# A change to a kernel

A Trainium2 kernel in Tile. Each change is traced through the code before it is run; then its result is given, and at the end why.

## The inputs

From the reference program:

~~~python
D_MODEL = 2048
BATCH = 1
SEQ = 256
DEPTH = 1
CONV_WIDTH = D_MODEL // 2
CONV_K = 3
HEAD_DIM = 128
ATTN_WIDTH = D_MODEL // 2
N_HEADS = ATTN_WIDTH // HEAD_DIM
D_FF = 4 * D_MODEL
BLOCK_Q = 128
EPS = 1e-6
SPLIT_SIZES = (CONV_WIDTH, CONV_WIDTH, CONV_WIDTH,
               ATTN_WIDTH, ATTN_WIDTH, ATTN_WIDTH,
               N_HEADS, D_MODEL, D_MODEL)
IN_COLS = sum(SPLIT_SIZES)
SPLIT_POINTS = tuple(int(v) for v in np.cumsum(SPLIT_SIZES)[:-1])
MIX_WIDTH = D_MODEL
ATTN_WIDTH_2 = MIX_WIDTH // 2
ATTN_HEADS = ATTN_WIDTH_2 // HEAD_DIM
POOL_WIDTH = MIX_WIDTH - ATTN_WIDTH_2
POOL_WINDOWS = (2, 4, 8, 16)
POOL_GROUPS = len(POOL_WINDOWS)
POOL_GROUP_WIDTH = POOL_WIDTH // POOL_GROUPS
IN_WIDTH = 3 * ATTN_WIDTH_2 + POOL_WIDTH
MOBA_BLOCK = 256
MOBA_TOPK = 3
Q_CHUNK = 64
REL_BUCKETS = 32
REL_MAX_DIST = 1024
D_FF_2 = 256 * ((8 * D_MODEL // 3 + 255) // 256)
CONV_WIDTH_2 = 3
NEG = -1e30
_drawn_inputs = setup_inputs
def setup_inputs(seed=0):
    out = dict(first_inputs(seed))
    for name, value in second_inputs(seed + 1).items():
        if name != "x":
            out[name + "_2"] = value
    return out
def setup_inputs(seed=0):
    import zlib
    import numpy as np
    out = dict(_drawn_inputs(seed))
    spreads = {}
    factors = {'b_gate': 8.0,
     'g_mlp': 3.001,
     'attn_norm_g_2': 4.535,
     'q_norm_g_2': 8.0,
     'k_norm_g_2': 8.0,
     'ffn_norm_g_2': 4.358,
     'conv_b_2': 8.0}
    for name, (base, spread) in spreads.items():
        noise = np.random.default_rng([zlib.crc32(name.encode()), seed]).standard_normal(out[name].shape)
        drawn = base * np.exp(spread * noise) if base else spread * noise
        out[name] = __import__('jax').numpy.asarray(drawn.astype(out[name].dtype))
    for name, factor in factors.items():
        out[name] = (out[name] * factor).astype(out[name].dtype)
    return out
~~~

## The kernel

This version passes the check below. Parts that the changes do not touch are left out, as marked.

~~~python
import heapq
import math
from contextlib import ExitStack
import numpy as np
import concourse.bass as bass
import concourse.tile as tile
from concourse import mybir
from concourse._compat import with_exitstack
F32 = mybir.dt.float32
F32R = mybir.dt.float32r
AF = mybir.ActivationFunctionType
OP = mybir.AluOpType
AX = mybir.AxisListType
PSUM = bass.MemoryType.PSUM
DRAM = bass.MemoryType.DRAM
P = 128
T = 256
TB = T // P
D = 2048
NH = 8
W1 = 1024
FF1 = 8192
FF2 = 5632
EPS = 1e-6
NEG = -1e30
CW = 512
MAXCOL = 384
C_IDENT, C_TRI, C_MASK, C_OH, C_MG = 0, 128, 256, 384, 768
C_ALL = C_MG + 4 * 384
def shape_constants():
    c = np.zeros((P, C_ALL), np.float32)
    i = np.arange(P)
    c[:, C_IDENT:C_IDENT + P] = np.eye(P)
    c[:, C_TRI:C_TRI + P] = i[:, None] <= i[None, :]
    c[:, C_MASK:C_MASK + P] = np.where(i[None, :] <= i[:, None], 0.0, NEG)
    n = np.maximum(np.arange(T), 16).astype(np.float32)
    steps = np.log(n / np.float32(16)) / np.float32(math.log(64)) * np.float32(16)
    bucket = np.where(np.arange(T) < 16, np.arange(T), np.minimum(16 + steps.astype(np.int32), 31))
    for m in range(383):
        dist = 255 - m
        if dist >= 0:
            c[bucket[dist], C_OH + m] = 1.0
        else:
            c[32, C_OH + m] = NEG
    s, t = np.arange(T)[:, None], np.arange(T)[None, :]
    for g, w in enumerate((2, 4, 8, 16)):
        mean = np.where((s <= t) & (s > t - w), 1.0 / np.minimum(t + 1, w), 0.0) - (s == t)
        c[:, C_MG + g * 384:C_MG + g * 384 + 256] = mean[:P]
        c[:, C_MG + g * 384 + 256:C_MG + (g + 1) * 384] = mean[P:, P:]
    return c
@with_exitstack
def tile_two_blocks(
    ctx: ExitStack, tc: tile.TileContext,
    x, g_mix, w_in, b_f, b_gate, conv_w, w_conv_out, w_attn_out, w_mix_out, g_mlp, w_ff1, w_ff2,
    g_final, attn_norm_g_2, w_in_2, q_norm_g_2, k_norm_g_2, rel_bias_2, pool_w_2, pool_scale_2,
    w_out_2, ffn_norm_g_2, w_up_2, conv_w_2, conv_b_2, w_down_2, cst, out,
):
    nc = tc.nc
    V, S, TE = nc.vector, nc.scalar, nc.tensor
    def pool(name, bufs, space=None):
        kw = {"space": space} if space else {}
        return ctx.enter_context(tc.tile_pool(name=name, bufs=bufs, **kw))
    const = pool("const", 1)
    raw_p = pool("raw", 4)
    wh_p = pool("wh", 4)
    wl_p = pool("wl", 4)
    k_p = pool("kk", 11)
    z_p = pool("z", 4)
    s_p = pool("s", 2)
    pt_p = pool("pt", 3)
    bg_p = pool("bg", 2)
    st_p = pool("st", 4)
    dr_p = pool("dr", 1, DRAM)
    acc_p = pool("acc", 2, PSUM)
    tr_p = pool("tr", 4, PSUM)
    ctx.enter_context(tc.manual_schedule())
    tasks, seq, now, ready = [], [0], [0], set()
# ... lines 78 to 94 stand in the diff
    gm_rows = const.tile([16, P], F32, name="gm_rows")
    nc.scalar.dma_start(cc, cst[:, 0:384])
    nc.sync.dma_start(xs[0], xr[:, :, 0:CW])
    nc.scalar.dma_start(gm_rows, g_mix[0].rearrange("(b c) -> b c", c=P))
    ident = cc[:, C_IDENT:C_IDENT + P]
    tri = cc[:, C_TRI:C_TRI + P]
    mask = cc[:, C_MASK:C_MASK + P]
    chunks, before = [], {}
    def add_chunk(w, row0s, c0, ncol, acts, evac):
        chunks.append((w, row0s, c0, ncol, acts, evac))
    K = {}
    def kt_tile(key):
        K[key] = k_p.tile([P, 2, 4, T], F32R, tag="k", name="k_" + key.replace(" ", "_"))
        return K[key]
# ... lines 109 to 146 stand in the diff
            S.activation(junk, xs[n][:, tb, :], AF.Square, accum_out=part[:, tb, n:n + 1])
    def rstd_of(part, name):
        tot = st_p.tile([P, 2], F32, tag="tot", name="tot")
        V.tensor_reduce(tot, part, AX.X, OP.add)
        y = const.tile([P, 2], F32, name=name)
        rstd(y, tot, D, 2)
        return y
    def part_tile(name):
        return const.tile([P, TB, 4], F32, name=name)
    R = {}
# ... lines 157 to 164 stand in the diff
        TE.transpose(p[:, 0, 0:16], gm_rows, ident[0:16, 0:16])
        V.tensor_copy(gm, p[:, 0, 0:16])
    vcol = const.tile([P, 10, 16], F32, name="vcol")
    VEC = {"g_mlp": 0, "g_final": 1, "attn_g": 2, "ffn_g": 3, "cw0": 4, "cw1": 5, "cw2": 6, "ps": 7, "qn": 8, "kn": 9}
    def col(name, i):
        return vcol[:, VEC[name], i:i + 1]
    ccol = const.tile([P, 4, 88], F32, name="ccol")
    gfa = const.tile([P, 16], F32, name="gfa")
    bfb = const.tile([P, NH], F32, name="bfb")
    def load_vectors():
        rows = k_p.tile([16, 10, P], F32, tag="k", name="vrows")
        V.memset(rows, 0.0)
        for name, ap in (("g_mlp", g_mlp), ("g_final", g_final), ("attn_g", attn_norm_g_2), ("ffn_g", ffn_norm_g_2)):
            ap = ap if name == "g_final" else ap[0]
            nc.gpsimd.dma_start(rows[:, VEC[name], :], ap.rearrange("(b c) -> b c", c=P))
        nc.gpsimd.dma_start(rows[0:8, 4:7, :], conv_w[0].rearrange("j (b c) -> b j c", c=P))
        nc.gpsimd.dma_start(rows[0:8, 7, :], pool_scale_2[0].rearrange("(b c) -> b c", c=P))
        nc.gpsimd.dma_start(rows[0:1, 8, :], q_norm_g_2)
        nc.gpsimd.dma_start(rows[0:1, 9, :], k_norm_g_2)
        nc.gpsimd.dma_start(bfb, bass.AP(tensor=b_f.tensor, offset=b_f.offset, ap=[[0, P], [1, NH]]))
        def task():
            p = tr_p.tile([P, 512], F32, tag="tr", name="p_v")
            for i in range(10):
                TE.transpose(p[:, i * 16:(i + 1) * 16], rows[:, i, :], ident[0:16, 0:16])
            V.tensor_copy(vcol, p[:, 0:160].rearrange("p (a b) -> p a b", b=16))
            V.tensor_scalar(vcol[:, VEC["qn"], 0:1], vcol[:, VEC["qn"], 0:1], P ** -0.5, None, op0=OP.mult)
            V.tensor_tensor(out=gfa, in0=vcol[:, VEC["g_final"], :], in1=vcol[:, VEC["attn_g"], :], op=OP.mult)
        later(8, task, "vcol")
    def load_conv_vectors():
        rows = z_p.tile([88, 4, P], F32, tag="z", name="crows")
        nc.gpsimd.dma_start(rows[:, 0:3, :], conv_w_2[0].rearrange("j (b c) -> b j c", c=P))
        nc.gpsimd.dma_start(rows[:, 3, :], conv_b_2[0].rearrange("(b c) -> b c", c=P))
        def task():
            p = tr_p.tile([P, 512], F32, tag="tr", name="p_v")
            for i in range(4):
                TE.transpose(p[:, i * 88:(i + 1) * 88], rows[:, i, :], ident[0:88, 0:88])
# ... lines 201 to 258 stand in the diff
    lf = const.tile([P, TB, NH], F32, name="lf")
    def evac_v(i):
        def evac(acc):
            if i == 0:
                AT[1, "v"] = k_p.tile([P, TB, W1], F32, tag="k", name="k_v")
            v = AT[1, "v"]
            c0, c1 = i * 344, min(i * 344 + 344, W1)
            for tb in range(TB):
                S.activation(v[:, tb, c0:c1], acc[:, tb, 0:c1 - c0], AF.Copy, scale=R["r1"][:, tb:tb + 1])
            if i == 2:
                forget(acc[:, :, 336:344])
        return evac
    def forget(lg):
        a = st_p.tile([P, TB, NH], F32, tag="lfa", name="lfa")
        for tb in range(TB):
            V.scalar_tensor_tensor(out=lf[:, tb, :], in0=lg[:, tb, :], scalar=R["r1"][:, tb:tb + 1], in1=bfb,
                                   op0=OP.mult, op1=OP.add)
        m = st_p.tile([P, TB, NH], F32, tag="lfm", name="lfm")
        V.tensor_scalar(m, lf, 0.0, None, op0=OP.min)
        V.scalar_tensor_tensor(out=a, in0=m, scalar=2.0, in1=lf, op0=OP.mult, op1=OP.subtract)
        S.activation(a, a, AF.Exp)
        S.activation(a, a, AF.Ln, bias=1.0)
        V.tensor_tensor(out=lf, in0=m, in1=a, op=OP.subtract)
        later(3, cumulated)
    def cumulated():
        p = tr_p.tile([P, 512], F32, tag="tr", name="p_c")
        ones = const.tile([P, P], F32, name="ones")
        V.memset(ones, 1.0)
        TE.matmul(p[:, 0:8], tri, lf[:, 0, :], start=True, stop=True)
        TE.matmul(p[:, 8:16], ones, lf[:, 0, :], start=True, stop=False)
        TE.matmul(p[:, 8:16], tri, lf[:, 1, :], start=False, stop=True)
        c = const.tile([P, TB, NH], F32, name="c")
        V.tensor_copy(c, p[:, 0:16].rearrange("p (a b) -> p a b", b=NH))
        AT["c"] = c
        q = tr_p.tile([P, 512], F32, tag="tr", name="p_c")
        TE.matmul(q[0:8, 0:P], lf[:, 0, :], tri, start=True, stop=True)
        TE.matmul(q[0:8, P:T], lf[:, 0, :], ones, start=True, stop=False)
        TE.matmul(q[0:8, P:T], lf[:, 1, :], tri, start=False, stop=True)
        cn = s_p.tile([NH, T], F32, tag="s", name="cn")
        S.mul(cn, q[0:8, 0:T], -1.0)
        cd = dr_p.tile([NH, T], F32, name="cd")
        nc.gpsimd.dma_start(cd, cn)
        for half in range(2):
            nb = k_p.tile([P, 4, MAXCOL], F32, tag="k", name="k_nb")
            o = cd.offset + half * 4 * T
            nc.gpsimd.dma_start(nb[:, :, 0:P], bass.AP(tensor=cd.tensor, offset=o, ap=[[0, P], [T, 4], [1, P]]))
            nc.gpsimd.dma_start(nb[:, :, P:MAXCOL], bass.AP(tensor=cd.tensor, offset=o, ap=[[0, P], [T, 4], [1, T]]))
            for c0 in (0, T):
                V.tensor_tensor(out=nb[:, :, c0:c0 + P], in0=nb[:, :, c0:c0 + P],
                                in1=mask[:, None, :].to_broadcast([P, 4, P]), op=OP.add)
            AT[1, "nb", half] = nb
    def evac_scaled(rname, then, mult=None):
        def evac(acc):
            z = z_p.tile([P, TB, CW], F32, tag="z", name="z")
            for tb in range(TB):
                S.activation(z[:, tb, :], acc[:, tb, :], AF.Copy, scale=R[rname][:, tb:tb + 1])
            then(z)
# ... lines 316 to 330 stand in the diff
        def evac(acc):
            z = CV["cc", half]
            for tb in range(TB):
                V.scalar_tensor_tensor(out=z[:, tb, :], in0=acc[:, tb, :], scalar=R["r1"][:, tb:tb + 1],
                                       in1=z[:, tb, :], op0=OP.mult, op1=OP.mult)
# ... lines 336 to 364 stand in the diff
    def bcast_row(ap1d, c0, n):
        t = bg_p.tile([P, CW], F32, tag="bg", name="bg")
        nc.gpsimd.dma_start(t[:, 0:n], bass.AP(tensor=ap1d.tensor, offset=ap1d.offset + c0, ap=[[0, P], [1, n]]))
        return t
    def evac_gate(which, n):
        def evac(acc):
            z = z_p.tile([P, TB, CW], F32, tag="z", name="z_g")
            b = GT.pop(("b", which, n))
            for tb in range(TB):
                V.scalar_tensor_tensor(out=z[:, tb, :], in0=acc[:, tb, :], scalar=R["r1"][:, tb:tb + 1], in1=b,
                                       op0=OP.mult, op1=OP.add)
            S.activation(z, z, AF.Sigmoid)
            GT[which, n] = z
        return evac
    def evac_co(n):
        def evac(acc):
            z = GT["c", n]
            V.tensor_tensor(out=z, in0=z, in1=acc, op=OP.mult)
        return evac
    def evac_ao(n):
        def evac(acc):
# ... lines 386 to 392 stand in the diff
            V.tensor_tensor(out=xs[n], in0=xs[n], in1=acc, op=OP.add)
            if then:
                then(n)
        return evac
    def next_acts(name, gfn, part, rname):
        def then(n):
            if n == 0:
                need("vcol")
            to_acts(name, n, gfn(), 2)
            squares(part, n)
            if n == 3:
                R[rname] = rstd_of(part, rname)
        return then
    def evac_ff(key):
        def evac(acc):
# ... lines 408 to 415 stand in the diff
        to_acts("i", n, gfa, 2)
        squares(part2, n)
        if n == 3:
            R["rf"] = rstd_of(part2, "rf")
            for m in range(4):
                later(5 + m, lambda m=m: final_norm(m))
    def final_norm(m):
        b = bcast_row(g_final, m * CW, CW)
        for tb in range(TB):
            V.scalar_tensor_tensor(out=xs[m][:, tb, :], in0=xs[m][:, tb, :], scalar=R["rf"][:, tb:tb + 1], in1=b,
                                   op0=OP.mult, op1=OP.mult)
        squares(part3, m)
        if m == 3:
            y = rstd_of(part3, "r3")
            V.tensor_tensor(out=y, in0=y, in1=R["rf"], op=OP.mult)
# ... lines 431 to 459 stand in the diff
        nc.gpsimd.dma_start(oh, cst[0:33, C_OH:C_OH + 384])
        rb = const.tile([33, NH], F32, name="rb")
        V.memset(rb[32:33, :], 1.0)
        nc.gpsimd.dma_start(rb[0:32, :], rel_bias_2.rearrange("h b -> b h"))
        def task():
            p = tr_p.tile([P, 512], F32, tag="tr", name="p_b")
            TE.matmul(p[0:8, 0:384], rb, oh, start=True, stop=True)
            e = s_p.tile([NH, 384], F32, tag="s", name="e")
            V.tensor_copy(e, p[0:8, 0:384])
            ed = dr_p.tile([NH, P * CW], F32, name="ed")
            nc.gpsimd.dma_start(bass.AP(tensor=ed.tensor, offset=ed.offset, ap=[[P * CW, NH], [CW + 1, P], [1, 383]]),
                                e[:, None, 0:383].to_broadcast([NH, P, 383]))
            AT["ed"] = ed
        later(8, task, "ed")
    def rel_bias_tiles():
        ed = AT["ed"]
        for half in range(2):
            nb = k_p.tile([P, 4, MAXCOL], F32, tag="k", name="k_nb")
            o = ed.offset + half * 4 * P * CW + 127
            for c0, o, n in ((0, o + P, P), (P, o, T)):
                nc.gpsimd.dma_start(nb[:, :, c0:c0 + n],
                                    bass.AP(tensor=ed.tensor, offset=o, ap=[[CW, P], [P * CW, 4], [1, n]]))
            AT[2, "nb", half] = nb
    def v2_done(half):
        def evac(acc):
            need("r3")
            if half == 0:
                AT[2, "v"] = k_p.tile([P, TB, W1], F32, tag="k", name="k_v")
            v = AT[2, "v"]
            for tb in range(TB):
                S.activation(v[:, tb, half * CW:(half + 1) * CW], acc[:, tb, :], AF.Copy, scale=R["r3"][:, tb:tb + 1])
        return evac
    PW = {}
    def load_pool(half):
        raw = raw_p.tile([P, 2, 2, T], F32, tag="raw", name="raw_pw")
        nc.sync.dma_start(raw, pool_w_2[0, 2 * half:2 * half + 2].rearrange("g (k p) c -> p g k c", p=P))
        mg = z_p.tile([P, 2, 384], F32, tag="z", name="mg")
        c0 = C_MG + 2 * half * 384
        nc.gpsimd.dma_start(mg, cst[:, c0:c0 + 768].rearrange("p (g c) -> p g c", c=384))
        PW["mg"], PW["raw"] = mg, raw
    def p2_done(half):
        def then(z):
            mg, raw = PW["mg"], PW["raw"]
            def mix(gg):
                p = tr_p.tile([P, 2, T], F32, tag="tr", name="p_t")
                for j in range(2):
# ... lines 506 to 518 stand in the diff
                        n = 0
                        for kt in range(2):
                            for a, b in ((wh, 0), (wh, 1), (wl, 0)):
                                TE.matmul(p[:, co, :], a[:, gg, kt, co * P:(co + 1) * P], k[:, b, 2 * gg + kt, :],
# ... lines 523 to 532 stand in the diff
        def then(z):
# ... lines 534 to 553 stand in the diff
    for i in range(3):
        add_chunk(wi, G4, 5120 + i * 344, 344, hT("h"), evac_v(i))
    for half in range(2):
        add_chunk(wi, G4, 3072 + half * CW, CW, hT("h"), evac_scaled("r1q", q1_done(half)))
        add_chunk(wi, G4, 4096 + half * CW, CW, hT("h"), evac_scaled("r1", k1_done(half)))
    for half in range(2):
        def keep_cc(z, half=half):
            CV["cc", half] = z
        add_chunk(wi, G4, 1024 + half * CW, CW, hT("h"), evac_scaled("r1", keep_cc))
        add_chunk(wi, G4, 2048 + half * CW, CW, hT("h"), evac_u(half))
        add_chunk(wi, G4, half * CW, CW, hT("h"), evac_scaled("r1", cb_done(half)))
    def load_bias(which, n):
        GT["b", which, n] = bcast_row(b_gate[0], (0 if which == "c" else D) + n * CW, CW)
    for n in range(4):
        before[len(chunks)] = lambda n=n: load_bias("c", n)
        add_chunk(wi, G4, 6152 + n * CW, CW, hT("h"), evac_gate("c", n))
        before[len(chunks)] = lambda n=n: load_bias("a", n)
        add_chunk(wi, G4, 8200 + n * CW, CW, hT("h"), evac_gate("a", n))
        add_chunk(w_conv_out[0], G4[:2], n * CW, CW, ["cy0", "cy1"], evac_co(n))
        add_chunk(w_attn_out[0], G4[:2], n * CW, CW, ["1a0", "1a1"], evac_ao(n))
    part1 = part_tile("part1")
    before[len(chunks)] = load_conv_vectors
    for n in range(4):
        add_chunk(w_mix_out[0], G4, n * CW, CW, hT("mg"),
                  evac_add(n, next_acts("f", lambda: vcol[:, VEC["g_mlp"], :], part1, "r2")))
    for blk in range(4):
        for i in range(4):
            j = 4 * blk + i
            add_chunk(w_ff1[0], G4, j * CW, CW, hT("f"), evac_ff(f"u{j}"))
        for n in range(4):
            add_chunk(w_ff2[0], [(4 * blk + i) * CW for i in range(4)], n * CW, CW, [f"u{4 * blk + i}" for i in range(4)],
                      evac_add(n, close_block if blk == 3 else None))
    wi2 = w_in_2[0]
    for half in range(2):
        if half == 0:
            before[len(chunks) + 1] = lambda: (need("r3"), need("ed"))
        add_chunk(wi2, G4, 2 * W1 + half * CW, CW, hT("i"), v2_done(half))
    for half in range(2):
        add_chunk(wi2, G4, half * CW, CW, hT("i"), evac_scaled("r3", q2_done(half)))
        add_chunk(wi2, G4, W1 + half * CW, CW, hT("i"), evac_scaled("r3", k2_done(half)))
    for half in range(2):
        before[len(chunks)] = lambda half=half: load_pool(half)
        add_chunk(wi2, G4, 3 * W1 + half * CW, CW, hT("i"), evac_scaled("r3", p2_done(half)))
    part4 = part_tile("part4")
    for n in range(4):
        add_chunk(w_out_2[0], [1024, 1536, 0, 512], n * CW, CW, ["m0", "m1", "2a0", "2a1"],
                  evac_add(n, next_acts("g", lambda: vcol[:, VEC["ffn_g"], :], part4, "r4")))
    outr = out[0].rearrange("(b p) d -> p b d", p=P)
    def store(n):
        nc.sync.dma_start(outr[:, :, n * CW:(n + 1) * CW], xs[n])
    j = 0
    for cnt in (4, 4, 3):
        js = list(range(j, j + cnt))
        j += cnt
        for jj in js:
            add_chunk(w_up_2[0], G4, jj * CW, CW, hT("g"), evac_scaled("r4", evac_up("g", jj, f"d{jj}")))
            add_chunk(w_up_2[0], G4, FF2 + jj * CW, CW, hT("g"), evac_scaled("r4", evac_up("v", jj, f"d{jj}")))
        for n in range(4):
            add_chunk(w_down_2[0], [jj * CW for jj in js], n * CW, CW, [f"d{jj}" for jj in js],
                      evac_add(n, store if j == 11 else None))
    wtiles = []
    for ci, (w, rows, c0, ncol, acts, evac) in enumerate(chunks):
        for gi, r0 in enumerate(rows):
            wtiles.append((ci, w, r0, c0, ncol, acts[gi], gi == 0, gi == len(rows) - 1, evac))
    units = [(ti, u) for ti in range(len(wtiles)) for u in range(2)]
    raws, split = {}, {}
    AHEAD, SPLIT_AHEAD = 4, 3
    def fetch(ti):
        _, w, r0, c0, ncol, *_ = wtiles[ti]
        raw = raw_p.tile([P, 4, CW], F32, tag="raw", name="raw")
        nc.sync.dma_start(raw[:, :, 0:ncol], w[r0:r0 + CW, c0:c0 + ncol].rearrange("(k p) c -> p k c", p=P))
        raws[ti] = raw
    def split_unit(ui):
        ti, u = units[ui]
        ncol = wtiles[ti][4]
        raw = raws[ti][:, 2 * u:2 * u + 2, 0:ncol]
        wh = wh_p.tile([P, 2, CW], F32R, tag="wh", name="wh")
        wl = wl_p.tile([P, 2, CW], F32R, tag="wl", name="wl")
        S.copy(wh[:, :, 0:ncol], raw)
        V.tensor_tensor(out=wl[:, :, 0:ncol], in0=raw, in1=wh[:, :, 0:ncol].bitcast(F32), op=OP.subtract)
        split[ui] = (wh, wl)
# ... lines 635 to 637 left out
    for n in range(1, 4):
        nc.sync.dma_start(xs[n], xr[:, :, n * CW:(n + 1) * CW])
# ... lines 640 to 644 left out
    need("h0 3")
# ... lines 646 to 649 left out
    V.tensor_scalar(r1q, R["r1"], P ** -0.5, None, op0=OP.mult)
# ... lines 651 to 656 left out
    for ui, (ti, u) in enumerate(units):
        ci, w, r0, c0, ncol, act, first, last, evac = wtiles[ti]
# ... lines 659 to 662 left out
        if first and u == 0:
            acc = acc_p.tile([P, TB, CW], F32, tag="acc", name="acc")
            if ci in before:
                before[ci]()
        wh, wl = split.pop(ui)
        for kk in range(2):
            kt = 2 * u + kk
            need(f"{act} {kt}")
            k = K[act]
            for tb in range(TB):
                xh, xl = (k[:, i, kt, tb * P:(tb + 1) * P] for i in range(2))
                o = acc[:, tb, 0:ncol]
                st, sp = first and kt == 0, last and kt == 3
                TE.matmul(o, xh, wh[:, kk, 0:ncol], start=st, stop=False)
                TE.matmul(o, xh, wl[:, kk, 0:ncol], start=False, stop=False)
                TE.matmul(o, xl, wh[:, kk, 0:ncol], start=False, stop=sp)
            now[0] += 1
            if not (last and kt == 3):
                run_due()
        if last and u == 1:
            evac(acc)
            run_due()
# ... lines 685 to 687 left out
def kernel(**inputs):
# ... lines 689 to 697 left out
    args.append(nc.dram_tensor("out_0_dram", (1, T, D), F32, kind="ExternalOutput").ap())
# ... lines 699 to 702 left out
~~~

## The check

Each version is built for the chip and then run in the instruction-level simulator with its race detector on. The run must end, and the outputs must be finite and agree with the reference within bounds. A version can fail by a data race, a semaphore race, a deadlock, NaN or inf, wrong values, a read of memory that it has not written, or a refusal by the build. The simulator fills memory that was never written with NaN and refuses most reads of bytes that still belong to an earlier tile. Tile gives a tile its slot at its first write; tiles of one tag take their slots in the order in which the code first writes them, while other ready work may be reordered; a deadlock over slots is found when the kernel is built.

## Change 1, to the kernel above

~~~diff
--- before.py
+++ after.py
@@ -78,17 +78,21 @@
     def later(delay, fn, *keys):
         seq[0] += 1
         heapq.heappush(tasks, (now[0] + delay, seq[0], fn, keys))
+    def chain(delay, stages, *keys, gap=1):
+        for i, fn in enumerate(stages):
+            later(delay + i * gap, fn, *(keys if i == len(stages) - 1 else ()))
     def run_one():
         _, _, fn, keys = heapq.heappop(tasks)
         fn()
         ready.update(keys)
-    def run_due(most=2):
+    def run_due(most=3):
         while tasks and most and tasks[0][0] <= now[0]:
             run_one()
             most -= 1
-    def need(key):
-        while key not in ready:
-            run_one()
+    def need(*keys):
+        for key in keys:
+            while key not in ready:
+                run_one()
     xs = [const.tile([P, TB, CW], F32, name=f"x{n}") for n in range(4)]
     xr = x[0].rearrange("(b p) d -> p b d", p=P)
     cc = const.tile([P, 384], F32, name="cc")
@@ -109,38 +113,49 @@
     def split_out(key, j, n, p, scales=None):
         if key not in K:
             kt_tile(key)
-        k = K[key]
-        if scales is None:
-            S.copy(k[:, 0, j:j + n, :], p)
-            V.tensor_tensor(out=k[:, 1, j:j + n, :], in0=p, in1=k[:, 0, j:j + n, :].bitcast(F32), op=OP.subtract)
-            return
-        for i in range(n):
-            S.activation(k[:, 0, j + i, :], p[:, i, :], AF.Copy, scale=scales[i])
-            V.scalar_tensor_tensor(out=k[:, 1, j + i, :], in0=p[:, i, :], scalar=scales[i],
-                                   in1=k[:, 0, j + i, :].bitcast(F32), op0=OP.mult, op1=OP.subtract)
-    def transposed(z, use, delay, keys=(), gap=1):
-        def task(b):
+        hi, lo = (K[key][:, h, j:j + n, :] for h in range(2))
+        def to_hi():
+            if scales is None:
+                S.copy(hi, p)
+            else:
+                for i in range(n):
+                    S.activation(hi[:, i, :], p[:, i, :], AF.Copy, scale=scales[i])
+        def to_lo():
+            if scales is None:
+                V.tensor_tensor(out=lo, in0=p, in1=hi.bitcast(F32), op=OP.subtract)
+            else:
+                for i in range(n):
+                    V.scalar_tensor_tensor(out=lo[:, i, :], in0=p[:, i, :], scalar=scales[i],
+                                           in1=hi[:, i, :].bitcast(F32), op0=OP.mult, op1=OP.subtract)
+        return [to_hi, to_lo]
+    def transposed(z, use, delay, keys=(), gap=1, lag=1, step=1):
+        def task(b, mine):
             p = tr_p.tile([P, 2, T], F32, tag="tr", name="p_t")
             for j in range(2):
                 for tb in range(TB):
                     TE.transpose(p[:, j, tb * P:(tb + 1) * P], z[:, tb, (2 * b + j) * P:(2 * b + j + 1) * P], ident)
-            use(b, p)
+            chain(lag, use(b, p), *mine, gap=step)
         for b in range(2):
-            mine = [k for i, k in enumerate(keys) if i // 2 == b]
-            later(delay + gap * b, lambda b=b: task(b), *mine)
+            later(delay + gap * b, lambda b=b: task(b, keys[2 * b:2 * b + 2]))
     def group_keys(key):
         return [f"{key} {j}" for j in range(4)]
     ehalf = const.tile([P, 8], F32, name="ehalf")
     V.memset(ehalf, -0.5)
-    def rstd(y, total, width, n):
+    def rstd(*a):
+        for step in rstd_steps(*a):
+            step()
+    def rstd_steps(y, total, width, n):
         v = st_p.tile([P, 8], F32, tag="sv", name="sv")[:, :n]
         t = st_p.tile([P, 8], F32, tag="stt", name="stt")[:, :n]
-        V.tensor_scalar(v, total, 1.0 / width, EPS, op0=OP.mult, op1=OP.add)
-        nc.gpsimd.tensor_tensor(out=y, in0=v, in1=ehalf[:, :n], op=OP.pow)
-        V.tensor_tensor(out=t, in0=y, in1=y, op=OP.mult)
-        V.tensor_tensor(out=t, in0=t, in1=v, op=OP.mult)
-        V.tensor_scalar(t, t, -0.5, 1.5, op0=OP.mult, op1=OP.add)
-        V.tensor_tensor(out=y, in0=y, in1=t, op=OP.mult)
+        def first():
+            V.tensor_scalar(v, total, 1.0 / width, EPS, op0=OP.mult, op1=OP.add)
+            nc.gpsimd.tensor_tensor(out=y, in0=v, in1=ehalf[:, :n], op=OP.pow)
+        def newton():
+            V.tensor_tensor(out=t, in0=y, in1=y, op=OP.mult)
+            V.tensor_tensor(out=t, in0=t, in1=v, op=OP.mult)
+            V.tensor_scalar(t, t, -0.5, 1.5, op0=OP.mult, op1=OP.add)
+            V.tensor_tensor(out=y, in0=y, in1=t, op=OP.mult)
+        return first, newton
     def squares(part, n):
         for tb in range(TB):
             junk = s_p.tile([P, CW], F32, tag="junk", name="junk", bufs=1)
@@ -157,8 +172,8 @@
     def to_acts(name, n, gcol, delay):
         key = f"{name}{n}"
         def use(b, p):
-            split_out(key, 2 * b, 2, p, [gcol[:, 4 * n + 2 * b + i:4 * n + 2 * b + i + 1] for i in range(2)])
-        transposed(xs[n], use, delay, group_keys(key))
+            return split_out(key, 2 * b, 2, p, [gcol[:, 4 * n + 2 * b + i:4 * n + 2 * b + i + 1] for i in range(2)])
+        transposed(xs[n], use, delay, group_keys(key), lag=0, step=0)
     gm = const.tile([P, 16], F32, name="gm")
     def gm_cols():
         p = tr_p.tile([P, 2, T], F32, tag="tr", name="p_t")
@@ -201,58 +216,59 @@
             V.tensor_copy(ccol, p[:, 0:352].rearrange("p (a b) -> p a b", b=88))
         later(8, task, "ccol")
     AT = {}
-    def head_scores(blk, h, key):
+    def head_task(blk, h, delay):
         half, hh = divmod(h, 4)
-        qk = AT[blk, "qk", half]
-        nb = AT[blk, "nb", half]
-        s = s_p.tile([P, CW], F32, tag="s", name="s_att")[:, 0:MAXCOL]
-        p = tr_p.tile([P, 512], F32, tag="tr", name="p_s")
-        TE.matmul(p[:, 0:P], qk[:, 0, hh, 0:P], qk[:, 1, hh, 0:P], start=True, stop=True)
-        TE.matmul(p[:, P:3 * P], qk[:, 0, hh, P:T], qk[:, 1, hh, :], start=True, stop=True)
-        if blk == 1:
-            c = AT["c"]
-            V.scalar_tensor_tensor(out=s[:, 0:P], in0=p[:, 0:P], scalar=c[:, 0, h:h + 1], in1=nb[:, hh, 0:P],
-                                   op0=OP.add, op1=OP.add)
-            V.scalar_tensor_tensor(out=s[:, P:], in0=p[:, P:MAXCOL], scalar=c[:, 1, h:h + 1], in1=nb[:, hh, P:],
-                                   op0=OP.add, op1=OP.add)
-        else:
-            V.tensor_tensor(out=s, in0=p[:, 0:MAXCOL], in1=nb[:, hh, :], op=OP.add)
-        st = st_p.tile([P, 6], F32, tag="sm", name="sm")
         cols = (slice(0, P), slice(P, MAXCOL))
-        for i in range(2):
-            V.tensor_reduce(st[:, i:i + 1], s[:, cols[i]], AX.X, OP.max, negate=True)
-        for i in range(2):
-            S.activation(s[:, cols[i]], s[:, cols[i]], AF.Exp, bias=st[:, i:i + 1], accum_out=st[:, 2 + i:3 + i])
-        V.reciprocal(st[:, 4:6], st[:, 2:4])
-        for i in range(2):
-            V.tensor_scalar(s[:, cols[i]], s[:, cols[i]], st[:, 4 + i:5 + i], None, op0=OP.mult)
+        t = {}
+        def scores():
+            need(f"{blk}q{half} {hh}", f"{blk}k{half} {hh}")
+            qk = AT[blk, "qk", half]
+            p = t["p"] = tr_p.tile([P, 512], F32, tag="tr", name="p_s")
+            TE.matmul(p[:, 0:P], qk[:, 0, hh, 0:P], qk[:, 1, hh, 0:P], start=True, stop=True)
+            TE.matmul(p[:, P:3 * P], qk[:, 0, hh, P:T], qk[:, 1, hh, :], start=True, stop=True)
+        def biased():
+            nb, p = AT[blk, "nb", half], t["p"]
+            s = t["s"] = s_p.tile([P, CW], F32, tag="s", name="s_att")[:, 0:MAXCOL]
+            st = t["st"] = st_p.tile([P, 6], F32, tag="sm", name="sm")
+            if blk == 1:
+                for i in range(2):
+                    V.scalar_tensor_tensor(out=s[:, cols[i]], in0=p[:, cols[i]], scalar=AT["c"][:, i, h:h + 1],
+                                           in1=nb[:, hh, cols[i]], op0=OP.add, op1=OP.add)
+            else:
+                V.tensor_tensor(out=s, in0=p[:, 0:MAXCOL], in1=nb[:, hh, :], op=OP.add)
+            for i in range(2):
+                V.tensor_reduce(st[:, i:i + 1], s[:, cols[i]], AX.X, OP.max, negate=True)
+        def exps():
+            s, st = t["s"], t["st"]
+            for i in range(2):
+                S.activation(s[:, cols[i]], s[:, cols[i]], AF.Exp, bias=st[:, i:i + 1], accum_out=st[:, 2 + i:3 + i])
+        def normal():
+            s, st = t["s"], t["st"]
+            V.reciprocal(st[:, 4:6], st[:, 2:4])
+            for i in range(2):
+                V.tensor_scalar(s[:, cols[i]], s[:, cols[i]], st[:, 4 + i:5 + i], None, op0=OP.mult)
         def turn():
-            p = tr_p.tile([P, 512], F32, tag="tr", name="p_p")
+            p = t["p"] = tr_p.tile([P, 512], F32, tag="tr", name="p_p")
             for i in range(3):
-                TE.transpose(p[:, i * P:(i + 1) * P], s[:, i * P:(i + 1) * P], ident)
-            pt = pt_p.tile([P, MAXCOL], F32, tag="pt", name="pt")
-            S.copy(pt, p[:, 0:MAXCOL])
-            AT[blk, "pt", h] = pt
-        later(4, turn, key)
-    def head_values(blk, h):
-        need(f"{blk}pt{h}")
-        half, hh = divmod(h, 4)
-        v, pt = AT[blk, "v"], AT[blk, "pt", h]
-        p = tr_p.tile([P, 2, T], F32, tag="tr", name="p_t")
-        TE.matmul(p[:, 0, :], v[:, 0, h * P:(h + 1) * P], pt[:, 0:T], start=True, stop=False)
-        TE.matmul(p[:, 0, P:T], v[:, 1, h * P:(h + 1) * P], pt[:, T:MAXCOL], start=False, stop=True)
-        split_out(f"{blk}a{half}", hh, 1, p[:, 0:1, :])
-    def head_task(blk, h, delay):
-        later(delay, lambda: head_scores(blk, h, f"{blk}pt{h}"))
+                TE.transpose(p[:, i * P:(i + 1) * P], t["s"][:, i * P:(i + 1) * P], ident)
+        def keep():
+            t["pt"] = pt_p.tile([P, MAXCOL], F32, tag="pt", name="pt")
+            S.copy(t["pt"], t["p"][:, 0:MAXCOL])
+        def values():
+            v, pt = AT[blk, "v"], t["pt"]
+            p = tr_p.tile([P, 2, T], F32, tag="tr", name="p_t")
+            TE.matmul(p[:, 0, :], v[:, 0, h * P:(h + 1) * P], pt[:, 0:T], start=True, stop=False)
+            TE.matmul(p[:, 0, P:T], v[:, 1, h * P:(h + 1) * P], pt[:, T:MAXCOL], start=False, stop=True)
+            chain(1, split_out(f"{blk}a{half}", hh, 1, p[:, 0:1, :]), f"{blk}a{half} {hh}")
+        chain(delay, [scores, biased, exps, normal, turn, keep, values])
     def qk_use(blk, half, which, scale=None):
         def use(b, p):
             if (blk, "qk", half) not in AT:
                 AT[blk, "qk", half] = k_p.tile([P, 2, 4, T], F32, tag="k", name="k_qk")
             o = AT[blk, "qk", half][:, which, 2 * b:2 * b + 2, :]
             if scale is None:
-                S.copy(o, p)
-            else:
-                S.activation(o, p, AF.Copy, scale=scale)
+                return [lambda: S.copy(o, p)]
+            return [lambda: S.activation(o, p, AF.Copy, scale=scale)]
         return use
     hT = lambda name: [f"{name}{n}" for n in range(4)]
     part0 = part_tile("part0")
@@ -316,15 +332,14 @@
         return evac
     def q1_done(half):
         def then(z):
-            transposed(z, qk_use(1, half, 0), 2)
+            transposed(z, qk_use(1, half, 0), 2, group_keys(f"1q{half}"))
         return then
     def k1_done(half):
         def then(z):
-            transposed(z, qk_use(1, half, 1), 2)
+            transposed(z, qk_use(1, half, 1), 2, group_keys(f"1k{half}"))
             for i in range(4):
                 h = 4 * half + i
-                head_task(1, h, 5 + 7 * i)
-                later(5 + 7 * i + 6, lambda h=h: head_values(1, h), f"1a{half} {i}")
+                head_task(1, h, 6 + 6 * i)
         return then
     CV = {}
     def evac_u(half):
@@ -336,29 +351,28 @@
             cv = z_p.tile([P, 4, T], F32, tag="z", name="z_cv")
             CV["y", half] = cv
             def use(b, p):
-                for j in range(2):
-                    i = 2 * b + j
-                    ch = half * 4 + i
-                    conv3(cv[:, i, :], p[:, j, :], [col(f"cw{t}", ch) for t in range(3)], 0.0)
-            transposed(z, use, 2)
+                c0 = half * 4 + 2 * b
+                return conv3(cv[:, 2 * b:2 * b + 2, :], p, lambda i, t: col(f"cw{t}", c0 + i), lambda i: 0.0)
+            transposed(z, use, 2, group_keys(f"u{half}"))
         return evac
     def conv3(o, u, w, bias):
-        S.activation(o, u, AF.Identity, bias=bias, scale=w[2])
-        V.scalar_tensor_tensor(out=o[:, 1:T], in0=u[:, 0:T - 1], scalar=w[1], in1=o[:, 1:T], op0=OP.mult, op1=OP.add)
-        V.scalar_tensor_tensor(out=o[:, 2:T], in0=u[:, 0:T - 2], scalar=w[0], in1=o[:, 2:T], op0=OP.mult, op1=OP.add)
-    def split_sb(key, j, n, a):
-        if key not in K:
-            kt_tile(key)
-        k = K[key]
-        S.copy(k[:, 0, j:j + n, :], a)
-        V.tensor_tensor(out=k[:, 1, j:j + n, :], in0=a, in1=k[:, 0, j:j + n, :].bitcast(F32), op=OP.subtract)
+        def last():
+            for i in range(2):
+                S.activation(o[:, i, :], u[:, i, :], AF.Identity, bias=bias(i), scale=w(i, 2))
+        def before():
+            for i in range(2):
+                for d in (1, 2):
+                    V.scalar_tensor_tensor(out=o[:, i, d:T], in0=u[:, i, 0:T - d], scalar=w(i, 2 - d), in1=o[:, i, d:T],
+                                           op0=OP.mult, op1=OP.add)
+        return [last, before]
     def cb_done(half):
         def then(z):
             cv = CV["y", half]
             def use(b, p):
                 a = cv[:, 2 * b:2 * b + 2, :]
-                V.tensor_tensor(out=a, in0=a, in1=p, op=OP.mult)
-                split_sb(f"cy{half}", 2 * b, 2, a)
+                need(f"u{half} {2 * b}")
+                return [lambda: V.tensor_tensor(out=a, in0=a, in1=p, op=OP.mult),
+                        *split_out(f"cy{half}", 2 * b, 2, a)]
             transposed(z, use, 2, group_keys(f"cy{half}"))
         return then
     GT = {}
@@ -386,7 +400,7 @@
             z, za = GT.pop(("c", n)), GT.pop(("a", n))
             V.tensor_tensor(out=za, in0=za, in1=acc, op=OP.mult)
             V.tensor_tensor(out=z, in0=z, in1=za, op=OP.add)
-            transposed(z, lambda b, p: split_out(f"mg{n}", 2 * b, 2, p), 2, group_keys(f"mg{n}"))
+            transposed(z, lambda b, p: split_out(f"mg{n}", 2 * b, 2, p), 3, group_keys(f"mg{n}"))
         return evac
     def evac_add(n, then=None):
         def evac(acc):
@@ -408,8 +422,8 @@
             z = z_p.tile([P, TB, CW], F32, tag="z", name="z_f")
             for tb in range(TB):
                 S.activation(z[:, tb, :], acc[:, tb, :], AF.Relu, scale=R["r2"][:, tb:tb + 1])
-            V.tensor_tensor(out=z, in0=z, in1=z, op=OP.mult)
-            transposed(z, lambda b, p: split_out(key, 2 * b, 2, p), 2, group_keys(key))
+            later(0, lambda: V.tensor_tensor(out=z, in0=z, in1=z, op=OP.mult))
+            transposed(z, lambda b, p: split_out(key, 2 * b, 2, p), 3, group_keys(key))
         return evac
     part2, part3 = part_tile("part2"), part_tile("part3")
     def close_block(n):
@@ -431,29 +445,35 @@
             R["r3"] = y
             ready.add("r3")
     def headnorm(z):
-        sq = z_p.tile([P, TB, CW], F32, tag="z", name="z_sq")
-        V.tensor_tensor(out=sq, in0=z, in1=z, op=OP.mult)
-        tot = st_p.tile([P, 8], F32, tag="hn", name="hn")
-        y = st_p.tile([P, 8], F32, tag="hy", name="hy")
-        V.tensor_reduce(tot, sq.rearrange("p b (h d) -> p (b h) d", d=P), AX.X, OP.add)
-        rstd(y, tot, P, 8)
-        zz = z.rearrange("p b (h d) -> p (b h) d", d=P)
-        V.tensor_tensor(out=zz, in0=zz, in1=y[:, :, None].to_broadcast([P, 8, P]), op=OP.mult)
+        t = {}
+        def square():
+            t["sq"] = z_p.tile([P, TB, CW], F32, tag="z", name="z_sq")
+            S.activation(t["sq"], z, AF.Square)
+        def total():
+            t["tot"] = st_p.tile([P, 8], F32, tag="hn", name="hn")
+            V.tensor_reduce(t["tot"], t["sq"].rearrange("p b (h d) -> p (b h) d", d=P), AX.X, OP.add)
+            t["y"] = st_p.tile([P, 8], F32, tag="hy", name="hy")
+            t["newton"] = rstd_steps(t["y"], t["tot"], P, 8)
+            t["newton"][0]()
+        def scaled():
+            t["newton"][1]()
+            zz = z.rearrange("p b (h d) -> p (b h) d", d=P)
+            V.tensor_tensor(out=zz, in0=zz, in1=t["y"][:, :, None].to_broadcast([P, 8, P]), op=OP.mult)
+        return [square, total, scaled]
     def q2_done(half):
         def then(z):
-            headnorm(z)
-            transposed(z, qk_use(2, half, 0, col("qn", 0)), 4)
+            chain(0, headnorm(z), gap=2)
+            transposed(z, qk_use(2, half, 0, col("qn", 0)), 6, group_keys(f"2q{half}"))
         return then
     def k2_done(half):
         def then(z):
-            headnorm(z)
-            transposed(z, qk_use(2, half, 1, col("kn", 0)), 4)
+            chain(0, headnorm(z), gap=2)
+            transposed(z, qk_use(2, half, 1, col("kn", 0)), 6, group_keys(f"2k{half}"))
             if half == 0:
                 rel_bias_tiles()
             for i in range(4):
                 h = 4 * half + i
-                head_task(2, h, 7 + 7 * i)
-                later(7 + 7 * i + 6, lambda h=h: head_values(2, h), f"2a{half} {i}")
+                head_task(2, h, 11 + 5 * i)
         return then
     def rel_bias_rows():
         oh = s_p.tile([33, 384], F32, tag="s", name="oh")
@@ -506,13 +526,16 @@
                     c0 = (2 * gg + j) * P
                     TE.matmul(p[:, j, :], z[:, 0, c0:c0 + P], mg[:, gg, 0:T], start=True, stop=False)
                     TE.matmul(p[:, j, P:T], z[:, 1, c0:c0 + P], mg[:, gg, T:MAXCOL], start=False, stop=True)
-                split_out(f"m{half}", 2 * gg, 2, p)
-            def project():
+                chain(1, split_out(f"m{half}", 2 * gg, 2, p), f"mix{half} {gg}")
+            def weights():
                 pw = k_p.tile([P, 2, 2, 2, T], F32R, tag="k", name="k_pw")
                 wh, wl = pw[:, 0], pw[:, 1]
                 S.copy(wh, raw)
                 V.tensor_tensor(out=wl, in0=raw, in1=wh.bitcast(F32), op=OP.subtract)
-                k = K[f"m{half}"]
+                PW["h"], PW["l"] = wh, wl
+            def project():
+                need(f"mix{half} 0", f"mix{half} 1")
+                k, wh, wl = K[f"m{half}"], PW["h"], PW["l"]
                 for gg in range(2):
                     p = tr_p.tile([P, 2, T], F32, tag="tr", name="p_t")
                     for co in range(2):
@@ -523,10 +546,12 @@
                                           start=(n == 0), stop=(n == 5))
                                 n += 1
                     g = 2 * half + gg
-                    split_out(f"m{half}", 2 * gg, 2, p, [col("ps", 2 * g + i) for i in range(2)])
+                    chain(1, split_out(f"m{half}", 2 * gg, 2, p, [col("ps", 2 * g + i) for i in range(2)]),
+                          *group_keys(f"m{half}")[2 * gg:2 * gg + 2])
+            later(1, weights)
             for gg in range(2):
                 later(2 + gg, lambda gg=gg: mix(gg))
-            later(5, project, *group_keys(f"m{half}"))
+            later(6, project)
         return then
     FU = {}
     def evac_up(which, j, key):
@@ -534,20 +559,20 @@
             cv = z_p.tile([P, 4, T], F32, tag="z", name="z_cv")
             def use(b, p):
                 a = cv[:, 2 * b:2 * b + 2, :]
-                for i in range(2):
-                    ch = (0 if which == "g" else 44) + 4 * j + 2 * b + i
-                    conv3(a[:, i, :], p[:, i, :], [ccol[:, t, ch:ch + 1] for t in range(3)], ccol[:, 3, ch:ch + 1])
-                if which == "g":
-                    sg = s_p.tile([P, 2, T], F32, tag="s", name="sg")
-                    S.activation(sg, a, AF.Sigmoid)
-                    V.tensor_tensor(out=a, in0=a, in1=sg, op=OP.mult)
-                else:
+                c0 = (0 if which == "g" else 44) + 4 * j + 2 * b
+                steps = conv3(a, p, lambda i, t: ccol[:, t, c0 + i:c0 + i + 1], lambda i: ccol[:, 3, c0 + i:c0 + i + 1])
+                if which == "v":
                     g = FU["g", j][:, 2 * b:2 * b + 2, :]
-                    V.tensor_tensor(out=a, in0=a, in1=g, op=OP.mult)
-                    split_sb(key, 2 * b, 2, a)
+                    need(f"gate{j} {2 * b}")
+                    return steps + [lambda: V.tensor_tensor(out=a, in0=a, in1=g, op=OP.mult), *split_out(key, 2 * b, 2, a)]
+                t = {}
+                def sigmoid():
+                    t["s"] = s_p.tile([P, 2, T], F32, tag="s", name="sg")
+                    S.activation(t["s"], a, AF.Sigmoid)
+                return steps + [sigmoid, lambda: V.tensor_tensor(out=a, in0=a, in1=t["s"], op=OP.mult)]
             if which == "g":
                 FU["g", j] = cv
-            transposed(z, use, 2, group_keys(key) if which == "v" else (), gap=2)
+            transposed(z, use, 2, group_keys(key if which == "v" else f"gate{j}"), gap=2)
         return then
     G4 = [0, 512, 1024, 1536]
     wi = w_in[0]
~~~

### Trace

1. The diff, hunk by hunk.
 - Hunk 1: adds `chain`, changes `most` from 2 to 3, and makes `need` take several keys.
 - Hunk 2: `split_out` returns `[to_hi, to_lo]`. `transposed` runs `use` and chains its stages (tag `tr`, 4 PSUM slots). `rstd` splits into two steps (`sv`, `stt`).
 - Hunk 3: `to_acts` uses lag 0 and step 0.
 - Hunk 4: attention heads become seven stages (tags `tr`, `s`, `sm`, `pt`, `k`).
 - Hunks 5-6: keys for q, k and u; `conv3` and `cb_done` are staged (tag `z`).
 - Hunks 7-8: `mg` and FF delays become 3, and the square is deferred.
 - Hunk 9: `headnorm` is staged, with new head spacing.
 - Hunks 10-11: the pool weights split earlier (`k_pw`), and `mix` keys are added.
 - Hunk 12: `evac_up` is staged with `gate` keys.

2. Can a stage run before its predecessor? The heap orders by (time, seq), and `chain` pushes stages with rising seq and non-falling time. The exception is a nested `need`: `scores` is already popped, and `need(...)` could pop `biased` before `t["p"]` exists. For block 1, let `k1_done` be at T. Transposes run at T+2 and T+3, and copies with keys at T+3 and T+4. The first `scores` is at T+6. For block 2 the transposes are at T+6 and T+7, the keys at T+8, and `scores` at T+11. The keys are set by then, so no nested pop happens. An early burst from a main-loop `need` pushes stages at `now+1`, sooner than any waiting `scores`.

3. Key names. `group_keys(f"u{half}")` yields "u0 0".."u1 3", and FF uses `evac_ff(f"u{j}")` with the same strings. `ready` is never cleared, so `need("u0 0")` in the first `w_ff2` chunk no longer waits. Is K["u0"] written by then? `evac_ff("u0")` is at T, its transposes at T+3 and T+4, and the last `to_lo` at T+6. The `w_ff2` chunk begins after u1, u2 and u3, at T+48. For u1 the evac is at T+16 and the read at T+52. Each FF chunk adds about seven tasks per 16 ticks, against three per tick. Both tiles are traced before the matmuls, and Tile orders the reads. The collision does no harm here. "gate", "mix", "1q" and "2k" collide with nothing printed.

4. `tr`, four slots, at a busy place: block 2, ticks from `k2_done(1)`. Heads start at 11, 16, 21 and 26. The pool half 0 evac is at 16, mixes at 18 and 19, and project at 22.
 - Tick 22 in seq order: `values` of the second head (one live), `biased` of the third head (frees its `p_s`), project (two more). That gives three live, or four if `p_s` were still held.
 - Tick 23 runs three of four tasks. Tick 24 takes the leftover `to_hi`, `normal` and a `to_lo`. Tick 25 takes both remaining `to_lo`, then `turn`.
 - The count stays within 4. The q transposes at 22 and 23 beside first-half heads reach three.

5. Pool half 1 to `w_out_2`: evac at T, mixes at T+2 and T+3, project at T+6, while `need("m1 0")` falls at T+4. The loop runs the mix splits, then project, whose `need` is met by keys "mix1 0" and "mix1 1". Project holds two banks after both mix banks are released. The second `split_out` overwrites only columns 2gg..2gg+1, after their matmuls are traced.

6. `k`, 11 slots.
 - Block 1: h×4, v, nb×2, qk0, 1a0, qk1 = 10. Later h×4, 1a×2, cy×2, mg0..mg2 = 11, and mg3 follows the last gate chunk that reads h.
 - Block 2, ticks from `k2_done(0)`: i×4, v, qk0, nb×2, 2a0, qk1 = 10. `biased` of head 3 is at 11+15+1 = 27, so qk0 and nb0 are free before 2a1.
 - With `weights` moved to tick 49: i×4, v, qk1, nb1, 2a0, `k_pw`, 2a1 (50), m0 (51) = 11. This fits exactly. Project at 54 frees `k_pw`, and the next one is written at 65.

7. `z`, four slots. `headnorm`: z and z_sq, then `mg` at the pool chunk's start, makes 3. Pool half 0 evac: z, mg0, mg1 = 3. `evac_up` v: gate cv, z, cv = 3; the v chain ends at T+9 before the next gate evac at T+16. Conv: cv and the cb z, then cc1 16 ticks later. None exceeds 4.

8. `s`, two slots. Head i writes `s` at start+1 and last reads it at start+4; spacings are 6 and 5, so one is live. `sg` spans one tick each for b=0 and b=1. `sm` spans +1 to +3. `pt` spans +5 to +6, over three slots. The halves are 32 ticks apart: block 1's last `values` is at 30, block 2's at 32.

9. Data order in the staged paths.
 - `headnorm` stages at 0, 2 and 4; the transposes of z are at 6 and 7, after the scaling. `newton` reads y after the pow is traced. `sv` and `stt` are made in `total` and first written there.
 - The FF square is at T, transposes at T+3.
 - `conv3`: `last` writes all T columns, then `before` adds d=1 and d=2 with weights `w(i,1)` and `w(i,0)`, as in the old form. `c0` is local to each `use` call.
 - `cb_done` waits on "u{half} {2b}", set after the `before` stage. The v path waits on "gate{j} {2b}", set by the sigmoid product.
 - `PW["h"]` of half 0 is read at 54, before half 1's write at 65.
 - `final_norm` overwrites xs at T+5, after the last transposes at T+3.

10. Operands and PSUM. `S.activation(t["sq"], z, AF.Square)` is an SBUF to SBUF ScalarE function. Slicing before `bitcast` selects the same bytes. ScalarE on i=1 and VectorE on i=0 may want one bank together. The Trainium skill's PSUM page says two engines on one bank × quadrant raise an error, reads included. Tile's bank tracking serializes such a pair within a tensor, which closes it. Every PSUM matmul group keeps its start and stop flags.

11. Start-up: the calls that queue the h transposes are left out. With lag 0, stages pushed at `now` run before any task due later. Even four tasks due on one tick would hold four banks, which fit.

12. Weighing: the riskiest new access is the `w_ff2` read of K["u0"] and K["u1"] under stale keys, closed by `evac_ff`'s `transposed(..., 3, group_keys(key))` finishing some 40 ticks earlier. Next is the exact fit of 11 `k` tiles with early `weights`. No cycle, unwritten read or misplaced value follows from the printed lines, so the forecast is a pass, with some doubt over the tight slot counts.

Verdict before the run: it passes the check (chance of passing: 82 in 100).

### Result

The version passed the check.

## Why change 1 passed

A near version read memory that it had not written, or went out of bounds:

~~~text
RuntimeError: Attempt to read data for sbuf tensor k_m0_11016 (id: 1623) accessed memory that's potentially conflicting with
  - k_f3_4902 (line 110, id: 721)
~~~

From that version to this one (the hunks that bear on the fault; 7 others are left out):

~~~diff
--- before.py
+++ after.py
@@ -86,11 +86,12 @@
         fn()
         ready.update(keys)
-    def run_due(most=2):
+    def run_due(most=3):
         while tasks and most and tasks[0][0] <= now[0]:
             run_one()
             most -= 1
-    def need(key):
-        while key not in ready:
-            run_one()
+    def need(*keys):
+        for key in keys:
+            while key not in ready:
+                run_one()
     xs = [const.tile([P, TB, CW], F32, name=f"x{n}") for n in range(4)]
     xr = x[0].rearrange("(b p) d -> p b d", p=P)
@@ -524,5 +527,5 @@
                     TE.matmul(p[:, j, :], z[:, 0, c0:c0 + P], mg[:, gg, 0:T], start=True, stop=False)
                     TE.matmul(p[:, j, P:T], z[:, 1, c0:c0 + P], mg[:, gg, T:MAXCOL], start=False, stop=True)
-                chain(1, split_out(f"m{half}", 2 * gg, 2, p))
+                chain(1, split_out(f"m{half}", 2 * gg, 2, p), f"mix{half} {gg}")
             def weights():
                 pw = k_p.tile([P, 2, 2, 2, T], F32R, tag="k", name="k_pw")
@@ -532,4 +535,5 @@
                 PW["h"], PW["l"] = wh, wl
             def project():
+                need(f"mix{half} 0", f"mix{half} 1")
                 k, wh, wl = K[f"m{half}"], PW["h"], PW["l"]
                 for gg in range(2):
~~~

The riskiest access is `project` reading `K["m0"]` while the `mix` stages that fill it are only queued. `chain` calls `later` when a task actually runs, so a late task dates its stages late, while `project` keeps its fixed `later(6, project)`. The rule is in the code: `heapq` orders by due time, then sequence.

The following is a hand count from `k2_done(1)`, assuming that the left-out lines pop nothing and that the near version's left-out hunks do not change these due times. With `most=2`, the second `mix`, due at 19, runs at 20. Its `to_lo` is then due at 22 with a later sequence than `project`, also 22, so the matmuls are traced before that write. The message fits: the read of `k_m0_11016` met bytes still held by `k_f3_4902`. It names the tile; the exact half of it is likely, not shown.

This version gives `mix` the key `f"mix{half} {gg}"`, set only by the last split stage, and `project` begins with `need(f"mix{half} 0", f"mix{half} 1")`. That forces the missing stages first at any backlog. `most=3` also lets the second `mix` run on time in this count. Neither line alone was run. In the kernel before the change, `mix` called `split_out` directly, so both writes were traced inside the task.

On a chip. No chip run of this version is shown, and a pass in the simulator leaves that open.

The trace in hindsight. The forecast was right. Step 5 came nearest: project's "`need` is met by keys "mix1 0" and "mix1 1"". It treated only half 1, though the message concerns m0, and no step considered that a late `mix` dates its stages after `project`.

Step 4 is false: "Tick 22 in seq order: `values` of the second head (one live), `biased` of the third head (frees its `p_s`), project". Four tasks are due on ticks 19, 20 and 21 against three run, so tick 22 takes the last mix `to_lo`, `values` and `biased`, and `project` runs at 23. "Tick 23 runs three of four tasks" is false too: three are due. So is "Tick 25 takes both remaining `to_lo`, then `turn`": tick 24 takes `normal`, a head's `to_lo` and project's first `to_hi`, and tick 25 takes project's second `to_hi`, `turn` and one `to_lo`. Steps 6 and 9 carry the slip on: project is due at 54 but runs at 55, still before 65.

Step 9 is also false in "`sv` and `stt` are made in `total` and first written there": of the two, `first` writes only `v`, and `t` (tag `stt`) is first written by `newton`, in `scaled`. In step 12, "some 40 ticks earlier" holds for u0 only; by step 3's own ticks u1 has about 30.

The pass settles the doubts over tight `k` and `tr` slots. Step 11 rested on left-out lines.

To carry over. When a task's writes are moved into stages queued when that task runs, check under a backlog each reader whose fixed delay was counted before it ran: a later nominal due time alone does not put the reader after them; a key set by the last stage, or a place behind that stage in its chain, does.
